# Ordering constraints handed to the kernel's own issue-order model, and cross-engine edges for buffer reuse

A Trainium2 kernel in Tile, reviewed for correctness before it was run.

## The reference

~~~python
import math
import jax, jax.numpy as jnp
from jax import lax
import numpy as np
D_MODEL = 1024
BATCH = 1
SEQ = 256
DEPTH = 2
D_MIX = D_MODEL
GLA_HEADS = 4
GLA_DV = 64
GLA_DK = GLA_DV // 2
GLA_GATE_RANK = 16
GLA_TAU = 16.0
GLA_CHUNK = 64
CONV_CH = D_MIX // 4
CONV_WIDTH = 31
SWA_Q_HEADS = 8
SWA_KV_HEADS = 2
SWA_HEAD_DIM = 64
SWA_WINDOW = 128
SWA_BLOCK = 128
D_FF = 2816
RMS_EPS = 1e-6
LN_EPS = 1e-5
kernel_name = "hybrid_gla_conformer_swa_macaron"
def _in_proj_widths():
    return [
        GLA_HEADS * GLA_DK,
        GLA_HEADS * GLA_DK,
        GLA_HEADS * GLA_DV,
        GLA_HEADS * GLA_DV,
        GLA_GATE_RANK,
        CONV_CH,
        CONV_CH,
        SWA_Q_HEADS * SWA_HEAD_DIM,
        SWA_KV_HEADS * SWA_HEAD_DIM,
        SWA_KV_HEADS * SWA_HEAD_DIM,
    ]
def rmsnorm(x, g):
    x32 = x.astype(jnp.float32)
    y = x32 * lax.rsqrt(jnp.mean(x32 * x32, axis=-1, keepdims=True) + RMS_EPS)
    return (y * g.astype(jnp.float32)).astype(x.dtype)
def swiglu_ffn(h, w_gate, w_up, w_down):
    return (jax.nn.silu(h @ w_gate) * (h @ w_up)) @ w_down
def gla_group(q, k, v, glog, r, norm_g):
    B, S, H, DK = q.shape
    DV = v.shape[-1]
    C = GLA_CHUNK
    N = S // C
    f32 = jnp.float32
    def chunks(t):
        return t.astype(f32).reshape(B, N, C, H, t.shape[-1]).transpose(1, 0, 3, 2, 4)
    qc = chunks(q) * (DK ** -0.5)
    kc = chunks(k)
    vc = chunks(v)
    bc = jnp.cumsum(chunks(glog), axis=3)
    causal = jnp.tril(jnp.ones((C, C), dtype=bool))[:, :, None]
    def step(state, inp):
        qn, kn, vn, bn = inp
        diff = bn[:, :, :, None, :] - bn[:, :, None, :, :]
        decay = jnp.where(causal, jnp.exp(jnp.where(causal, diff, 0.0)), 0.0)
        attn = jnp.einsum('bhid,bhjd,bhijd->bhij', qn, kn, decay)
        o = jnp.einsum('bhij,bhjv->bhiv', attn, vn) \
            + jnp.einsum('bhid,bhdv->bhiv', qn * jnp.exp(bn), state)
        b_last = bn[:, :, -1:, :]
        state = jnp.exp(b_last[:, :, 0, :])[..., None] * state \
            + jnp.einsum('bhjd,bhjv->bhdv', kn * jnp.exp(b_last - bn), vn)
        return state, o
    s0 = jnp.zeros((B, H, DK, DV), f32)
    _, o = lax.scan(step, s0, (qc, kc, vc, bc))
    o = o.transpose(1, 0, 3, 2, 4).reshape(B, S, H, DV)
    o = o * lax.rsqrt(jnp.mean(o * o, axis=-1, keepdims=True) + RMS_EPS) * norm_g.astype(f32)
    o = o.reshape(B, S, H * DV) * jax.nn.silu(r.astype(f32))
    return o.astype(q.dtype)
def conv_group(a, g, conv_w, conv_b, ln_g, ln_b):
    u = a * jax.nn.sigmoid(g)
    y = lax.conv_general_dilated(
        u, conv_w[:, None, :].astype(u.dtype), window_strides=(1,),
        padding=[(CONV_WIDTH - 1, 0)], dimension_numbers=('NWC', 'WIO', 'NWC'),
        feature_group_count=CONV_CH) + conv_b
    y32 = y.astype(jnp.float32)
    mu = jnp.mean(y32, axis=-1, keepdims=True)
    var = jnp.mean(jnp.square(y32 - mu), axis=-1, keepdims=True)
    y32 = (y32 - mu) * lax.rsqrt(var + LN_EPS) * ln_g.astype(jnp.float32) + ln_b.astype(jnp.float32)
    return jax.nn.silu(y32).astype(a.dtype)
def swa_group(q, k, v, sinks):
    B, S, _ = q.shape
    BLK, HKV, DH = SWA_BLOCK, SWA_KV_HEADS, SWA_HEAD_DIM
    G = SWA_Q_HEADS // HKV
    nb = S // BLK
    qb = q.reshape(B, nb, BLK, HKV, G, DH)
    kb = k.reshape(B, nb, BLK, HKV, DH)
    vb = v.reshape(B, nb, BLK, HKV, DH)
    def with_prev(t):
        prev = jnp.pad(t, ((0, 0), (1, 0), (0, 0), (0, 0), (0, 0)))[:, :-1]
        return jnp.concatenate([prev, t], axis=2)
    kk, vv = with_prev(kb), with_prev(vb)
    s = jnp.einsum('bnqhgd,bnkhd->bnhgqk', qb, kk).astype(jnp.float32) * (DH ** -0.5)
    qi = jnp.arange(BLK)[:, None]
    kj = jnp.arange(2 * BLK)[None, :]
    dist = qi - kj + BLK
    blk = jnp.arange(nb)[:, None, None]
    valid = (dist >= 0) & (dist < SWA_WINDOW) & ((blk > 0) | (kj >= BLK))
    slopes = jnp.exp2(-8.0 * (jnp.arange(SWA_Q_HEADS, dtype=jnp.float32) + 1.0) / SWA_Q_HEADS)
    slopes = slopes.reshape(HKV, G)
    s = s - slopes[:, :, None, None] * dist.astype(jnp.float32)
    s = jnp.where(valid[None, :, None, None], s, -jnp.inf)
    sink = jnp.broadcast_to(sinks.astype(jnp.float32).reshape(HKV, G)[None, None, :, :, None, None],
                            s.shape[:-1] + (1,))
    p = jax.nn.softmax(jnp.concatenate([s, sink], axis=-1), axis=-1)[..., :-1]
    o = jnp.einsum('bnhgqk,bnkhd->bnqhgd', p.astype(v.dtype), vv)
    return o.reshape(B, S, SWA_Q_HEADS * DH)
def hybrid_mixer(h, w_in, gla_w_gate2, gla_b_gate, gla_norm_g, conv_w, conv_b,
                 conv_ln_g, conv_ln_b, swa_sinks, w_out):
    B, S, _ = h.shape
    p = h @ w_in
    offsets = np.cumsum(_in_proj_widths())[:-1].tolist()
    gq, gk, gv, gr, glr, ca, cg, sq, sk, sv = jnp.split(p, offsets, axis=-1)
    glog = jax.nn.log_sigmoid((glr @ gla_w_gate2 + gla_b_gate).astype(jnp.float32)) / GLA_TAU
    o_gla = gla_group(gq.reshape(B, S, GLA_HEADS, GLA_DK), gk.reshape(B, S, GLA_HEADS, GLA_DK),
                      gv.reshape(B, S, GLA_HEADS, GLA_DV), glog.reshape(B, S, GLA_HEADS, GLA_DK),
                      gr, gla_norm_g)
    o_conv = conv_group(ca, cg, conv_w, conv_b, conv_ln_g, conv_ln_b)
    o_swa = swa_group(sq, sk, sv, swa_sinks)
    return jnp.concatenate([o_gla, o_conv, o_swa], axis=-1) @ w_out
def setup_inputs(seed: int = 0) -> dict:
    key = jax.random.key(seed)
    ks = jax.random.split(key, 16)
    f32 = jnp.float32
    d_in = sum(_in_proj_widths())
    nrm = lambda k, shape, scale: jax.random.normal(k, shape, f32) * scale
    return {
        "x": jax.random.normal(ks[0], (BATCH, SEQ, D_MODEL), f32),
        "norm_g": 1.0 + nrm(ks[1], (DEPTH, 6, D_MODEL), 0.05),
        "ffn_w_gate": nrm(ks[2], (DEPTH, 2, D_MODEL, D_FF), D_MODEL ** -0.5),
        "ffn_w_up": nrm(ks[3], (DEPTH, 2, D_MODEL, D_FF), D_MODEL ** -0.5),
        "ffn_w_down": nrm(ks[4], (DEPTH, 2, D_FF, D_MODEL), D_FF ** -0.5),
        "w_in": nrm(ks[5], (DEPTH, D_MODEL, d_in), D_MODEL ** -0.5),
        "gla_w_gate2": nrm(ks[6], (DEPTH, GLA_GATE_RANK, GLA_HEADS * GLA_DK), GLA_GATE_RANK ** -0.5),
        "gla_b_gate": nrm(ks[7], (DEPTH, GLA_HEADS * GLA_DK), 0.1),
        "gla_norm_g": 1.0 + nrm(ks[8], (DEPTH, GLA_HEADS, GLA_DV), 0.05),
        "conv_w": nrm(ks[9], (DEPTH, CONV_WIDTH, CONV_CH), CONV_WIDTH ** -0.5),
        "conv_b": nrm(ks[10], (DEPTH, CONV_CH), 0.02),
        "conv_ln_g": 1.0 + nrm(ks[11], (DEPTH, CONV_CH), 0.05),
        "conv_ln_b": nrm(ks[12], (DEPTH, CONV_CH), 0.02),
        "swa_sinks": nrm(ks[13], (DEPTH, SWA_Q_HEADS), 0.5),
        "w_out": nrm(ks[14], (DEPTH, D_MIX, D_MODEL), D_MIX ** -0.5),
    }
def reference(x, norm_g, ffn_w_gate, ffn_w_up, ffn_w_down, w_in, gla_w_gate2, gla_b_gate,
              gla_norm_g, conv_w, conv_b, conv_ln_g, conv_ln_b, swa_sinks, w_out):
    for l in range(DEPTH):
        g = norm_g[l]
        h = swiglu_ffn(rmsnorm(x, g[0]), ffn_w_gate[l, 0], ffn_w_up[l, 0], ffn_w_down[l, 0])
        x = x + 0.5 * rmsnorm(h, g[1])
        h = hybrid_mixer(rmsnorm(x, g[2]), w_in[l], gla_w_gate2[l], gla_b_gate[l], gla_norm_g[l],
                         conv_w[l], conv_b[l], conv_ln_g[l], conv_ln_b[l], swa_sinks[l], w_out[l])
        x = x + rmsnorm(h, g[3])
        h = swiglu_ffn(rmsnorm(x, g[4]), ffn_w_gate[l, 1], ffn_w_up[l, 1], ffn_w_down[l, 1])
        x = x + 0.5 * rmsnorm(h, g[5])
    return x
_drawn_inputs = setup_inputs
def setup_inputs(seed=0):
    import zlib
    import numpy as np
    out = dict(_drawn_inputs(seed))
    spreads = {}
    factors = {'conv_ln_b': 4.034}
    for name, (base, spread) in spreads.items():
        noise = np.random.default_rng([zlib.crc32(name.encode()), seed]).standard_normal(out[name].shape)
        drawn = base * np.exp(spread * noise) if base else spread * noise
        out[name] = __import__('jax').numpy.asarray(drawn.astype(out[name].dtype))
    for name, factor in factors.items():
        out[name] = (out[name] * factor).astype(out[name].dtype)
    return out
~~~

## The kernel before

This version deadlocked:

~~~text
DeadlockException: Deadlock detected!
Tile tr_21_127 (needed by I-128, InstMatmult from kernel.py::234) is waiting for a slot of tag 'tr' of pool 'pa' (bufs=2); all of that tag's slots are held by tr_20_114, tr_3_83.
Tile raw_39_174 (needed by I-177, InstDMACopy from kernel.py::136) is waiting for a slot of tag 'raw' of pool 'wp' (bufs=4); all of that tag's slots are held by raw_27_149, raw_30_155, raw_33_162, raw_36_168.
If the tiles on a line above must be live at the same time, raise bufs= for their tag or give some of them another tag.
  line 1029, in kernel: with tile.TileContext(nc) as tc:
~~~

Parts that the change does not touch are left out, as marked.

~~~python
from contextlib import ExitStack
import concourse.bass as bass
import concourse.tile as tile
from concourse import mybir
from concourse._compat import with_exitstack
F32 = mybir.dt.float32
F32R = mybir.dt.float32r
U8 = mybir.dt.uint8
BF16 = mybir.dt.bfloat16
AF = mybir.ActivationFunctionType
ALU = mybir.AluOpType
AX = mybir.AxisListType
PSUM = bass.MemoryType.PSUM
P = 128
D = 1024
S = 256
T = S // P
KT = D // P
DEPTH = 2
D_FF = 2816
CHUNKS = [384, 512, 512, 512, 512, 384]
RMS_EPS = 1e-6
LN_EPS = 1e-5
TAPS = 31
WIN = 2064
C_ID = 0
C_HM = 128
C_M1 = 132
C_DIST = 260
C_M64 = 516
C_M16 = 644
C_M4 = 772
C_KEEP = C_DIST
C_SUM = 900
E_SETS = [(s_, R) for s_, rs in ((16, (1, 2, 3)), (4, (1, 2, 3)), (1, (1, 2, 3, 4))) for R in rs]
E_OFF = [sum(P // 4 * r for _, r in E_SETS[:v]) for v in range(len(E_SETS) + 1)]
E_L = E_OFF[-1]
E_16, E_4, E_B = E_L + P, E_L + P + 96, E_L + P + 192
E_N = E_B + P
C_N = C_SUM + E_N
@with_exitstack
def trunk_kernel(
    ctx: ExitStack,
    tc: tile.TileContext,
    x_d, norm_g, w_gate, w_up, w_down, w_in, w2_d, bg_d, gng_d, cw_d, cb_d,
    lng_d, lnb_d, sink_d, w_out, cst_d, out_d,
):
    nc = tc.nc
    V, G, A, PE = nc.vector, nc.gpsimd, nc.scalar, nc.tensor
    cp = ctx.enter_context(tc.tile_pool(name="cp", bufs=1))
    wp = ctx.enter_context(tc.tile_pool(name="wp", bufs=1))
    ap = ctx.enter_context(tc.tile_pool(name="ap", bufs=1))
    mp = ctx.enter_context(tc.tile_pool(name="mp", bufs=1))
    sp = ctx.enter_context(tc.tile_pool(name="sp", bufs=2))
    pa = ctx.enter_context(tc.tile_pool(name="pa", bufs=2, space=PSUM))
# ... lines 56 to 59 left out
    def ps_tile(tag):
        return pa.tile([P, 512], F32, tag=tag, name=nm(tag), bufs=2)
    A.preload_act_table_set("silu_and_others")
    xs = []
    for t in range(T):
        xt = ap.tile([P, D], F32, tag=f"x{t}", name=nm("x"))
# ... lines 66 to 68 left out
    cst = cp.tile([P, C_KEEP], F32, tag="cst", name="cst")
    A.dma_start(out=cst[:, 0:P], in_=cst_d[:, 0:P])
    grow = mp.tile([96, P], F32, tag="sc", name="grow", bufs=2)
# ... lines 72 to 74 left out
    DSPLIT = 2
    EARLY = 2
    def ffn_units(l, f):
        first = {}
        offs = [sum(CHUNKS[:c]) for c in range(len(CHUNKS) + 1)]
        def cols(nme, src, c):
            first[(nme, c)] = len(units)
            for kp in range(KT // 2):
                units.append((
                    src[l, f, kp * 256:(kp + 1) * 256, offs[c]:offs[c + 1]].rearrange("(k p) n -> p k n", p=P),
                    2, CHUNKS[c], "f"))
        def down(c, i0, i1):
            for i in range(i0, i1):
                first[("d", c, i)] = len(units)
                r = offs[c] + i * P
                units.append((w_down[l, f, r:r + P, :].rearrange("(k p) n -> p k n", p=P), 1, D, "f"))
        nch = len(CHUNKS)
        for c in range(nch):
            cols("g", w_gate, c)
# ... lines 94 to 98 left out
        down(nch - 1, 0, CHUNKS[nch - 1] // P)
        return first
    ORDER = "ckqba"
    GROUPS = [dict(c=("c", 784, 512), k=("k", 1808, 256), q=("q", 1296, 512), b=("b", 392, 392), a=("a", 0, 392))[n] for n in ORDER]
    PT = ['gu', 'ga', 'gu', 'ga', 'gu']
    WO_TAG = ('gu', 'sa')
    SCRIPT = ("c0 k0 c1 T016 k1 q0 S00 S01 T08 q1 O00 T010 O01 S11 S10 b0 G0 O10 R0 b1 G1 O11 R1 T0108"
              " Y0 Y1 a0 T016 Z1 Z0 K0 a1 L0 K1 P0 W03 L1 W01 P1 W01 C0 W11 W03 A0 W11 C1 T04 W16")
    WO_ORDER = [4, 5, 6, 7, 2, 3, 0, 1]
    def mix_units(l):
        first = {}
        for nme, off, w in GROUPS:
            first[nme] = len(units)
            for kp in range(KT // 2):
                units.append((
                    w_in[l, kp * 256:(kp + 1) * 256, off:off + w].rearrange("(k p) n -> p k n", p=P),
                    2, w, "m"))
        first["o"] = len(units)
        for kt in WO_ORDER:
            units.append((
                w_out[l, kt * P:(kt + 1) * P, :].rearrange("(k p) n -> p k n", p=P),
                1, D, "m"))
        return first
    plan = []
    for l in range(DEPTH):
        plan.append((ffn_units(l, 0), mix_units(l), ffn_units(l, 1)))
    NB = 8
    RAW = 4
    split = {}
    state = {"emitted": 0, "released": 0, "m": 0}
    def emit_unit(i):
        src, nk, w, kind = units[i]
        raw = wp.tile([P, 1024], F32, tag="raw", name=nm("raw"), bufs=RAW)
        hi = wp.tile([P, 1024], F32R, tag="hi", name=nm("hi"), bufs=NB)
        lo = wp.tile([P, 1024], F32R, tag="lo", name=nm("lo"), bufs=NB)
# ... lines 134 to 141 left out
        if kind == "m":
            state["m"] += 1
            if (state["m"] - 1) % 28 >= 8 and state["m"] % 2 != 0:
                eng = G
        eng.tensor_tensor(out=lo[:, :n], in0=raw[:, :n], in1=hi[:, :n].bitcast(F32), op=ALU.subtract)
        split[i] = (hi[:, :n].rearrange("p (k n) -> p k n", k=nk),
                    lo[:, :n].rearrange("p (k n) -> p k n", k=nk))
    def top_up():
        while state["emitted"] < len(units) and state["emitted"] - state["released"] < NB:
            emit_unit(state["emitted"])
            state["emitted"] += 1
    def done(n):
        state["released"] += n
        top_up()
    def mm3(out, xh, xl, wh, wl, start, stop):
        PE.matmul(out=out, lhsT=xh, rhs=wh, start=start, stop=False)
        PE.matmul(out=out, lhsT=xh, rhs=wl, start=False, stop=False)
        PE.matmul(out=out, lhsT=xl, rhs=wh, start=False, stop=stop)
    gT = cp.tile([P, 96], F32, tag="gT", name="gT")
    pg = ps_tile("tr")
    PE.transpose(out=pg[:, :96], in_=grow, identity=ident[:96, :96])
    V.tensor_copy(out=gT, in_=pg[:, :96])
    w2 = cp.tile([17, DEPTH, P], F32, tag="w2", name="w2")
    sums = cp.tile([P, E_N], F32R, tag="sums", name="sums")
    snk = cp.tile([P, DEPTH, 8], F32, tag="snk", name="snk")
    cwT = cp.tile([P, DEPTH, 2, 32], F32, tag="cwT", name="cwT")
    mhalf = cp.tile([P, 4], F32, tag="mhalf", name="mhalf")
    G.memset(mhalf, -0.5)
    one = cp.tile([P, 1], F32, tag="one", name="one")
    alibi = cp.tile([P, 8, S], BF16, tag="alibi", name="alibi")
    masks = cp.tile([P, 3, P], U8, tag="masks", name="masks")
    kbd = cp.tile([P, 2, 2, S], F32, tag="kbd", name="kbd")
    upad = cp.tile([P, 2, TAPS - 1 + S], F32, tag="upad", name="upad")
    kk = cp.tile([P, 11, P], F32, tag="kk", name="kk")
    def bcast(dst, src):
        A.dma_start(out=dst, in_=src.partition_broadcast(P))
    def late_setup():
        with tc.issue_after(state["silu"].ins):
            late_setup_body()
    def late_setup_body():
        late[0]()
        A.dma_start(out=cst[:, P:C_KEEP], in_=cst_d[:, P:C_KEEP])
        tb = mp.tile([P, C_SUM - C_KEEP], F32, tag="sc", name="tb", bufs=2)
        A.dma_start(out=tb, in_=cst_d[:, C_KEEP:C_SUM])
        for h in range(8):
            G.tensor_scalar(out=alibi[:, h, :], in0=tb[:, 0:S], scalar1=-(2.0 ** -(h + 1)), scalar2=None, op0=ALU.mult)
        G.tensor_copy(out=masks.rearrange("p m n -> p (m n)"), in_=tb[:, S:S + 3 * P])
        A.dma_start(out=w2[:16], in_=w2_d.rearrange("l r n -> r l n"))
        A.dma_start(out=w2[16:17], in_=bg_d.rearrange("(o l) n -> o l n", o=1))
        for o in range(0, E_N, 576):
            ts = mp.tile([P, 576], F32, tag="sc", name=nm("ts"), bufs=2)
            A.dma_start(out=ts, in_=cst_d[:, C_SUM + o:C_SUM + o + 576])
            V.tensor_copy(out=sums[:, o:o + 576], in_=ts)
        cwr = mp.tile([32, DEPTH, 256], F32, tag="sc", name="cwr", bufs=2)
        A.dma_start(out=cwr[:TAPS], in_=cw_d.rearrange("l k c -> k l c"))
        A.dma_start(out=cwr[TAPS:TAPS + 1], in_=cb_d.rearrange("(o l) c -> o l c", o=1))
        bcast(snk, sink_d)
        pc = ps_tile("tr")
        for l in range(DEPTH):
            for c in range(2):
                j = l * 2 + c
                PE.transpose(out=pc[:, j * 32:(j + 1) * 32], in_=cwr[:, l, c * P:(c + 1) * P], identity=ident[:32, :32])
        V.tensor_copy(out=cwT.rearrange("p l c k -> p (l c k)"), in_=pc[:, :P])
        G.memset(one, 1.0)
        G.memset(kbd, 0.0)
        G.memset(upad, 0.0)
        G.memset(kk, 0.0)
    def gpost_load(l, n):
        g = ap.tile([P, D], F32, tag="gpost", name=nm("gpost"))
        nc.sync.dma_start(out=g, in_=norm_g[l, n].partition_broadcast(P))
        return g
    def rstd_of(ss, m=1.0):
        r = sp.tile([P, 1], F32, tag="rstd", name=nm("rstd"), bufs=8)
        v = sp.tile([P, 1], F32, tag="var", name=nm("var"), bufs=2)
# ... lines 216 to 218 left out
    def sumsq(halves, m=1.0):
        ss = sp.tile([P, 2], F32, tag="ss", name=nm("ss"), bufs=4)
        for h, src in enumerate(halves):
            junk = sp.tile([P, 512], F32, tag="junk", name=nm("junk"), bufs=1)
            A.activation(out=junk, in_=src, func=AF.Square, scale=m / 32.0, accum_out=ss[:, h:h + 1])
        return ss
    def pre(t, l, n):
        x = xs[t]
        r = rstd_of(sumsq([x[:, 0:512], x[:, 512:1024]])) if (t, l, n) != (0, 0, 0) else None
        hi = [ap.tile([P, P], F32R, tag=f"xh{t}_{k}", name=nm("xh")) for k in range(KT)]
        lo = [ap.tile([P, P], F32R, tag=f"xl{t}_{k}", name=nm("xl")) for k in range(KT)]
# ... lines 230 to 246 left out
    def post(t, acc, g, m):
        r = rstd_of(sumsq([acc[0], acc[1]], m), m * m)
        ys = []
        for h in range(2):
            y = ap.tile([P, 512], F32, tag="h", name=nm("y"), bufs=2)
# ... lines 252 to 256 left out
    def ffn(first, xT, after, setup=None):
# ... lines 258 to 262 left out
        def mm_tile(ps, u0, kps, t, w):
            hi, lo, _ = xT[t]
            for kp in kps:
                wh, wl = split[u0 + kp]
# ... lines 267 to 269 left out
        def act(t, w, pg_, pu_):
            r = xT[t][2]
            sg = ap.tile([P, 512], F32, tag="sg", name=nm("sg"), bufs=2)
            state["silu"] = A.activation(out=sg[:, :w], in_=pg_[:, :w], func=AF.Silu, scale=r)
            return sg
        def hh(t, w, sg, pu_):
            r = xT[t][2]
            h = ap.tile([P, 512], F32, tag="h", name=nm("h"), bufs=2)
            V.scalar_tensor_tensor(out=h[:, :w], in0=pu_[:, :w], scalar=r, in1=sg[:, :w], op0=ALU.mult, op1=ALU.mult)
            return h
        def tr(c, t, w, h):
# ... lines 281 to 284 left out
            hi = ap.tile([P, 4, P], F32R, tag=f"hh{t}", name=nm("hh"), bufs=2)
            lo = ap.tile([P, 4, P], F32R, tag=f"hl{t}", name=nm("hl"), bufs=2)
# ... lines 287 to 289 left out
            hTs[(c, t)] = (hi, lo)
        nch = len(CHUNKS)
        def down_t(c, t):
            hi, lo = hTs[(c, t)]
# ... lines 294 to 297 left out
            for i, h in ih:
                wh, wl = split[first[("d", c, i)]]
                mm3(acc[t][h], hi[:, i, :], lo[:, i, :], wh[:, 0, h * 512:(h + 1) * 512],
                    wl[:, 0, h * 512:(h + 1) * 512], c == 0 and i == 0, last and i == n - 1)
        def down(c, i0, i1):
            for i in range(i0, i1):
                wh, wl = split[first[("d", c, i)]]
                for t in range(T):
                    hi, lo = hTs[(c, t)]
                    for h in range(2):
                        mm3(acc[t][h], hi[:, i, :], lo[:, i, :], wh[:, 0, h * 512:(h + 1) * 512],
                            wl[:, 0, h * 512:(h + 1) * 512], c == 0 and i == 0, False)
                done(1)
        for c, w in enumerate(CHUNKS):
            ug, uu = first[("g", c)], first[("u", c)]
            if c == 0:
                for t in range(T):
# ... lines 315 to 320 left out
                    if t == 0:
                        xT[1] = xT[1]()
                    sg = act(t, w, pg_, pu_)
                    for kp in range(4):
# ... lines 325 to 333 left out
                        mm_tile(pgs[t], ug, [kp], t, w)
                    done(1)
                sgs = [act(t, w, pgs[t], None) for t in range(T)]
                if c == 1 and setup is not None:
                    setup()
                n = EARLY if c == nch - 1 else CHUNKS[c - 1] // P
                down(c - 1, 0, n // DSPLIT)
                pus = [ps_tile("gu") for _ in range(T)]
                for kp in range(4):
                    for t in range(T):
                        mm_tile(pus[t], uu, [kp], t, w)
                    done(1)
                hs = [hh(t, w, sgs[t], pus[t]) for t in range(T)]
                down(c - 1, n // DSPLIT, n)
                for t in range(T):
                    tr(c, t, w, hs[t])
        for t in range(T):
            for c in (nch - 2, nch - 1):
                down_t(c, t)
                if t == T - 1:
                    done(CHUNKS[c] // P - (EARLY if c == nch - 2 else 0))
            if t == 0:
                x0 = after(t, acc[t])
        return [x0, lambda: after(1, acc[1])]
    def sigm(out, in_, scale):
        A.activation(out=out, in_=in_, func=AF.Exp, scale=scale)
        A.activation(out=out, in_=out, func=AF.Ln, bias=one)
        A.activation(out=out, in_=out, func=AF.Exp, scale=-1.0)
    def mixer(l, first, xT, after):
        with tc.issue_after(state["silu"].ins):
            ld = A.preload_act_table_set("natural_log_exp_and_others")
        with tc.issue_after(ld.ins):
            return mixer_body(l, first, xT, after)
    def mixer_body(l, first, xT, after):
        gng = mp.tile([P, 256], F32, tag="gng", name=nm("gng"))
        bcast(gng, gng_d[l].rearrange("h d -> (h d)"))
        lng = mp.tile([P, 256], F32, tag="lng", name=nm("lng"))
        bcast(lng, lng_d[l])
        lnb = mp.tile([P, 256], F32, tag="lnb", name=nm("lnb"))
        bcast(lnb, lnb_d[l])
        nr = {}
        def neg(t):
            nr[t] = sp.tile([P, 1], F32, tag="nr", name=nm("nr"), bufs=2)
            G.tensor_scalar(out=nr[t], in0=xT[t][2], scalar1=-1.0, scalar2=None, op0=ALU.mult)
        neg(0)
        def proj(nme, t, w, last):
            ps = ps_tile(PT[ORDER.index(nme)])
            hi, lo, _ = xT[t]
            for kp in range(4):
                wh, wl = split[first[nme] + kp]
                for i in range(2):
                    k = kp * 2 + i
                    mm3(ps[:, :w], hi[k], lo[k], wh[:, i, :], wl[:, i, :], k == 0, k == KT - 1)
                if last:
                    done(1)
            return ps
        oh = [[ap.tile([P, 4, P], F32R, tag=f"hh{t}", name=nm("oh"), bufs=2) for _ in range(2)] for t in range(T)]
        ol = [[ap.tile([P, 4, P], F32R, tag=f"hl{t}", name=nm("ol"), bufs=2) for _ in range(2)] for t in range(T)]
        def cat_T(t, ks, cat, ps):
            n = len(ks)
            hf, k0 = ks[0] // 4, ks[0] % 4
            for i in range(n):
                PE.transpose(out=ps[:, i * P:(i + 1) * P], in_=cat[:, i * P:(i + 1) * P], identity=ident)
            pv = ps[:, :n * P].rearrange("p (k n) -> p k n", k=n)
            hi, lo = oh[t][hf][:, k0:k0 + n, :], ol[t][hf][:, k0:k0 + n, :]
            A.copy(out=hi, in_=pv)
            V.tensor_tensor(out=lo, in0=pv, in1=hi.bitcast(F32), op=ALU.subtract)
        def tmp(ring, w=256, parts=P):
            r = mp.tile([P, 256], F32, tag=f"t{ring}", name=nm(f"t{ring}"), bufs={"c": 3, "g": 4, "s": 3}[ring])
            return r[:parts, :w]
        v_ = [mp.tile([P, 256], F32, tag=f"gv{t}", name=nm("gv")) for t in range(T)]
        gr = [mp.tile([P, 256], F32, tag=f"gr{t}", name=nm("gr")) for t in range(T)]
        glr = [mp.tile([P, 17], F32, tag=f"glr{t}", name=nm("glr")) for t in range(T)]
        for t in range(T):
            G.memset(glr[t][:, 16:17], 1.0)
        qk = [mp.tile([P, 256], F32, tag=f"qk{t}", name=nm("qk")) for t in range(T)]
        def conv_in(t, ps):
            sg = tmp("c")
            sigm(sg, ps[:, 256:512], nr[t])
            u = tmp("c")
            V.scalar_tensor_tensor(out=u, in0=ps[:, 0:256], scalar=xT[t][2], in1=sg, op0=ALU.mult, op1=ALU.mult)
            pt = ps_tile("tr")
            for c in range(2):
# ... lines 417 to 419 left out
        def ev_b(t, ps):
            r = xT[t][2]
            A.activation(out=v_[t][:, 136:256], in_=ps[:, 0:120], func=AF.Copy, scale=r)
            A.activation(out=gr[t], in_=ps[:, 120:376], func=AF.Copy, scale=r)
            A.activation(out=glr[t][:, 0:16], in_=ps[:, 376:392], func=AF.Copy, scale=r)
        def gate_r(t):
            sr = tmp("g")
            sigm(sr, gr[t], -1.0)
            G.tensor_tensor(out=gr[t], in0=sr, in1=gr[t], op=ALU.mult)
            G.tensor_tensor(out=gr[t], in0=gr[t], in1=gng, op=ALU.mult)
        def ev_a(t, ps):
            r = xT[t][2]
            A.activation(out=qk[t], in_=ps[:, 0:256], func=AF.Copy, scale=r)
            A.activation(out=v_[t][:, 0:136], in_=ps[:, 256:392], func=AF.Copy, scale=r)
        kx = mp.tile([P, 2, P], F32, tag="kx", name=nm("kx"))
        def gla_gate(t):
# ... lines 436 to 447 left out
            zh = mp.tile([P, P], F32R, tag="zh", name=nm("zh"))
            zl = mp.tile([P, P], F32R, tag="zl", name=nm("zl"))
            A.copy(out=zh, in_=zm)
            V.tensor_tensor(out=zl, in0=zm, in1=zh.bitcast(F32), op=ALU.subtract)
            E = mp.tile([P, E_N], F32, tag="E", name=nm("E"), bufs=2)
            for o in range(0, E_N, 512):
                n = min(512, E_N - o)
                pe_ = ps_tile("ga")
                PE.matmul(out=pe_[:, :n], lhsT=zh, rhs=sums[:, o:o + n], start=True, stop=False)
                PE.matmul(out=pe_[:, :n], lhsT=zl, rhs=sums[:, o:o + n], start=False, stop=True)
                A.activation(out=E[:, o:o + n], in_=pe_[:, :n], func=AF.Exp, scale=1.0 / 16.0)
            return E, E[:, E_B:E_B + P]
        def gla_qk(t, E, eb):
# ... lines 461 to 478 left out
            qh = ap.tile([P, 512], F32, tag="h", name=nm("qh"), bufs=2).rearrange("p (h n) -> p h n", h=4)
            for h in range(4):
                A.activation(out=qh[:, h, :], in_=qT, func=AF.Copy, scale=hm[:, h:h + 1])
            q16 = mp.tile([P, 4, 2, 48], F32, tag="q16", name=nm("q16"))
            q4 = mp.tile([P, 4, 8, 12], F32, tag="q4", name=nm("q4"))
            q64 = ap.tile([P, 512], F32, tag="h", name=nm("q64"), bufs=2).rearrange("p (h n) -> p h n", h=4)
# ... lines 485 to 493 left out
        def gla_lev(t, qh, q16, q4, q64):
            at = ap.tile([P, 512], F32, tag="sg", name=nm("at"), bufs=2).rearrange("p (h n) -> p h n", h=4)
# ... lines 496 to 517 left out
        def gla_out(t, at, q64):
            src = [(at, v_[t])]
            if t == 1:
                a2 = ap.tile([P, 512], F32, tag="sg", name=nm("at2"), bufs=2).rearrange("p (h n) -> p h n", h=4)
# ... lines 522 to 528 left out
            for h in range(4):
                for j, (a_, vv) in enumerate(src):
                    PE.matmul(out=po[:, h * 64:(h + 1) * 64], lhsT=a_[:, h, :], rhs=vv[:, h * 64:(h + 1) * 64],
                              start=j == 0, stop=j == len(src) - 1)
            og = tmp("g")
            A.copy(out=og, in_=po[:, :256])
            sq = tmp("g")
            A.activation(out=sq, in_=og, func=AF.Square, scale=0.125)
            s4 = sp.tile([P, 4], F32, tag="s4", name=nm("s4"))
            V.tensor_reduce(out=s4, in_=sq.rearrange("p (h d) -> p h d", h=4), axis=AX.X, op=ALU.add)
            G.tensor_scalar(out=s4, in0=s4, scalar1=RMS_EPS, scalar2=None, op0=ALU.add)
            r4 = sp.tile([P, 4], F32, tag="r4", name=nm("r4"))
# ... lines 541 to 545 left out
        yt = sp.tile([P, 512], F32, tag="junk", name=nm("cy"), bufs=1)
# ... lines 547 to 570 left out
        def some_taps(n):
            for _ in range(min(n, len(taps))):
                taps.pop(0)()
        def conv_out(t, y):
# ... lines 575 to 577 left out
            st = sp.tile([P, 6], F32, tag="bst", name=nm("bst"))
            V.bn_stats(out=st, in_=py[:, :256])
            mv = sp.tile([P, 2], F32, tag="bmv", name=nm("bmv"))
            V.bn_aggr(out=mv, in_=st)
            rs = sp.tile([P, 1], F32, tag="brs", name=nm("brs"))
            G.tensor_scalar(out=rs, in0=mv[:, 1:2], scalar1=LN_EPS, scalar2=None, op0=ALU.add)
            G.tensor_tensor(out=rs, in0=rs, in1=mhalf[:, 0:1], op=ALU.pow)
            nmr = sp.tile([P, 1], F32, tag="nmr", name=nm("nmr"))
            G.tensor_scalar(out=nmr, in0=mv[:, 0:1], scalar1=rs, scalar2=-1.0, op0=ALU.mult, op1=ALU.mult)
            yn = tmp("c")
            A.activation(out=yn, in_=py[:, :256], func=AF.Identity, scale=rs, bias=nmr)
            V.tensor_tensor(out=yn, in0=yn, in1=lng, op=ALU.mult)
            V.tensor_tensor(out=yn, in0=yn, in1=lnb, op=ALU.add)
            sy = tmp("c")
            sigm(sy, yn, -1.0)
            V.tensor_tensor(out=yn, in0=yn, in1=sy, op=ALU.mult)
            return yn
        sv = [mp.tile([P, P], F32, tag=f"sv{t}", name=nm("sv")) for t in range(T)]
        def kv_in(t, ps):
            r = xT[t][2]
            kd = tmp("s").rearrange("p (g r d) -> p g r d", g=2, r=2)
            A.activation(out=kd, in_=ps[:, 0:P].rearrange("p (g d) -> p g d", g=2).unsqueeze(2).to_broadcast([P, 2, 2, 64]),
# ... lines 600 to 607 left out
        def swa_q(t, ps):
            q = mp.tile([P, 512], F32, tag="pT", name=nm("sq"), bufs=2)
            A.activation(out=q, in_=ps, func=AF.Copy, scale=xT[t][2])
            pt = ps_tile("sa")
            for p_ in range(4):
                PE.transpose(out=pt[:, p_ * P:(p_ + 1) * P], in_=q[:, p_ * P:(p_ + 1) * P], identity=ident)
            qp = mp.tile([P, 4, P], F32, tag="qp", name=nm("qp"))
            A.activation(out=qp, in_=pt.rearrange("p (a n) -> p a n", a=4), func=AF.Copy, scale=0.125)
            return qp
        def swa_scores(t, g, qp):
            W = P * (t + 1)
            if t == 0:
                sc = ap.tile([P, 512], F32, tag="sg", name=nm("sc"), bufs=2).rearrange("p (h n) -> p h n", h=4)
            else:
                sc = mp.tile([P, 4, W], F32, tag="sc", name=nm("sc"), bufs=2)
            sk = snk[:, l, 4 * g:4 * g + 4]
            mx = sp.tile([P, 4], F32, tag="mx", name=nm("mx"), bufs=4)
# ... lines 625 to 633 left out
            es = sp.tile([P, 4], F32, tag="es", name=nm("es"), bufs=4)
# ... lines 635 to 637 left out
            ls = sp.tile([P, 4], F32, tag="ls", name=nm("ls"), bufs=4)
# ... lines 639 to 641 left out
            rl = sp.tile([P, 4], F32, tag="rl", name=nm("rl"), bufs=4)
            V.reciprocal(out=rl, in_=ls)
            return sc, rl
        def swa_out(t, g, sc, rl):
            nk = t + 1
            pT = []
            for kb in range(nk):
# ... lines 649 to 651 left out
                pt_ = mp.tile([P, 4, P], F32, tag="pT", name=nm("pT"), bufs=2)
# ... lines 653 to 667 left out
        def wo(t, i0, n):
            if t not in accs:
                accs[t] = [ps_tile(WO_TAG[t]) for _ in range(2)]
            for i in range(i0, i0 + n):
                kt = WO_ORDER[i]
                wh, wl = split[first["o"] + i]
                for h in range(2):
                    mm3(accs[t][h], oh[t][kt // 4][:, kt % 4, :], ol[t][kt // 4][:, kt % 4, :], wh[:, 0, h * 512:(h + 1) * 512],
# ... lines 676 to 679 left out
        def run(op):
            f, t = op[0], int(op[1])
            g = int(op[2:]) if len(op) > 2 else 0
            if f in ORDER:
                ps = proj(f, t, dict(c=512, k=256, q=512, b=392, a=392)[f], t == T - 1)
                if f == ORDER[0] and t == 0:
                    xT[1] = xT[1]()
                    neg(1)
                if f == "q":
# ... lines 689 to 716 left out
            elif f == "A":
                x0[t] = after(t, accs[t])
        wn, x0 = [0, 0], {}
        for op in SCRIPT.split():
            run(op)
        return [x0[0], lambda: after(1, accs[1])]
    late = []
    xT = [pre(0, 0, 0), lambda: pre(1, 0, 0)]
    top_up()
    for l in range(DEPTH):
        fa, fm, fb = plan[l]
        def step(n, half, nn):
            gp = []
            def load():
                gp.append(gpost_load(l, n))
            if (l, n) != (0, 1):
                load()
            else:
                late.append(load)
            def after(t, acc):
                post(t, acc, gp[0], 2.0 if half else 1.0)
                if nn is not None:
                    return pre(t, *nn)
                for h in range(2):
                    nc.sync.dma_start(out=out_d[t * P:(t + 1) * P, h * 512:(h + 1) * 512],
                                      in_=xs[t][:, h * 512:(h + 1) * 512])
            return after
        xT = ffn(fa, xT, step(1, True, (l, 2)), late_setup if l == 0 else None)
        xT = mixer(l, fm, xT, step(3, False, (l, 4)))
        xT = ffn(fb, xT, step(5, True, (l + 1, 0) if l < DEPTH - 1 else None))
    xT[1]()
    arrange(tc)
LAT = {("PE", "Activation"): .04, ("PE", "DVE"): .04, ("DVE", "PE"): .055, ("Activation", "PE"): .055,
       ("DMA", "PE"): .06, ("DVE", "Pool"): .08, ("Activation", "Pool"): .08, ("DMA", "Pool"): .08}
PIPE = .165
class Acc:
    def __init__(self, a):
        b = a.bass_ap
        t = b.tensor
        self.tile = t if type(t).__name__ == "Tile" else None
        self.pat = [tuple(q) for q in b.ap]
        self.n = 1
        for _, q in self.pat[1:]:
            self.n *= q
        self.bytes = self.pat[0][1] * self.n * 4
        if self.tile is None:
            return
        row = 1
        for q in t.shape[1:]:
            row *= q
        self.r = "float32r" in str(b.dtype)
        self.psum = bass.MemoryType.PSUM in str(t.space)
        self.p0, self.c0 = b.offset // row, b.offset % row
        self.p1 = self.p0 + self.pat[0][1]
        self.c1 = self.c0 + 1 + sum((q - 1) * s for s, q in self.pat[1:])
    def meets(self, o):
        return self.p0 < o.p1 and o.p0 < self.p1 and self.c0 < o.c1 and o.c0 < self.c1
    def holds(self, o):
        return self.p0 <= o.p0 and self.p1 >= o.p1 and self.c0 <= o.c0 and self.c1 >= o.c1
class Op:
    def __init__(self, k, i):
# ... lines 778 to 780 left out
        pick = lambda q: [Acc(a) for a in q if getattr(a, "bass_ap", None) is not None]
        self.all_r, self.all_w = pick(i.ins), pick(i.outs)
        self.r = [a for a in self.all_r if a.tile is not None]
        self.w = [a for a in self.all_w if a.tile is not None]
# ... lines 785 to 787 left out
        self.dma = self.op == "DMACopy"
        self.pre, self.tiles = {}, []
        self.cost()
    def cost(self):
# ... lines 792 to 794 left out
        e, op = self.eng, self.op
        self.after = 0.
        if self.dma:
            self.busy, self.after = (.37 if e == "SP" else .45), None
            self.bytes = max(a.bytes for a in self.all_r + self.all_w)
            return
        if e == "PE":
# ... lines 802 to 806 left out
            else:
                b = 2 * max(2 * n / 2400, s * .112 / 128)
            self.busy, self.after = b, b + PIPE
        elif e == "Activation":
            if op == "LoadActFuncSet":
                self.busy = self.after = 1.28
                return
            t = .158 + .00083 * n if psum else .195 + .00084 * n
            if op == "Activation":
                t += .095 * min(one, 2) - (.02 if one == 0 else 0)
            self.busy, self.after = t - .10, t
            if len(self.w) == 2:
                self.busy, self.after = t + .09, t + .19
        elif e == "DVE":
            two = len([a for a in self.r if a.n > 1]) > 1
            if op == "BNStats":
                t = .42
# ... lines 824 to 829 left out
            else:
                t = (.205 if op == "ISA" else .145) + .00105 * max(n, 1)
            self.busy, self.after = t - .085, t
            if op == "ISA":
                self.busy, self.after = t + .03, t + .08
        elif e == "Pool":
            if op == "Memset":
# ... lines 837 to 841 left out
            else:
                t = .24 + .001 * n
            self.busy, self.after = t + .078, t
        else:
            self.busy = 0.
def order_of_issue(ops):
    seen, psum_last = {}, {}
    tables = dict(kind=None, load=None, now=[], before=[])
    tile, tags = {}, {}
    for o in ops:
        for a in o.r:
            for p, b, wr in seen.get(a.tile.name, ()):
                if wr and p is not o and a.meets(b):
                    o.pre[p.k] = True
        for a in o.w:
            for p, b, wr in seen.get(a.tile.name, ()):
                if p is not o and a.meets(b):
                    o.pre[p.k] = True
        for a in o.w:
            h = [x for x in seen.get(a.tile.name, ()) if not a.holds(x[1])]
            seen[a.tile.name] = h + [(o, a, True)]
        for a in o.r:
            seen.setdefault(a.tile.name, []).append((o, a, False))
        if o.eng == "PE":
            t = o.w[0].tile.name
            if t in psum_last:
                o.pre.setdefault(psum_last[t].k, False)
            psum_last[t] = o
        if o.op == "LoadActFuncSet":
            for p in tables["now"]:
                o.pre.setdefault(p.k, False)
            tables["load"] = o
        kind = "s" if o.func == "Silu" else "e" if o.func in ("Exp", "Ln") else None
        if kind:
            if kind != tables["kind"]:
                tables.update(kind=kind, before=tables["now"], now=[])
            for p in tables["before"] + ([tables["load"]] if tables["load"] else []):
                o.pre.setdefault(p.k, False)
            tables["now"].append(o)
        for a in o.r + o.w:
            t = a.tile
            if t.name not in tile:
                own = tags.setdefault(t.tag, dict(slots=[None] * t.tag_meta.bufs, next=0, n=0))
                tile[t.name] = dict(tag=own, i=own["n"], left=0, end=0., slot=None)
                own["n"] += 1
            if t.name not in o.tiles:
                o.tiles.append(t.name)
                tile[t.name]["left"] += 1
    n = len(ops)
    post = [[] for _ in ops]
    wait = [len(o.pre) for o in ops]
    for o in ops:
        for p, data in o.pre.items():
            post[p].append((o.k, data))
    engs = ("PE", "Activation", "DVE", "Pool", "SP", "X")
    ready = {e: [] for e in engs}
    for o in ops:
        if not wait[o.k]:
            ready[o.eng].append(o.k)
    at, free, out, known = [0.] * n, dict.fromkeys(engs, 0.), {e: [] for e in engs}, {}
    landed = 0.
    first = []
    def room(o):
        when = 0.
# ... lines 906 to 917 left out
    for _ in range(n):
        for e in engs:
            if e not in known:
                c = None
                for k in ready[e]:
                    when = room(ops[k])
                    if when is None:
                        continue
# ... lines 926 to 931 left out
        start, k = min(c for c in known.values() if c is not None)
        o = ops[k]
        end = start + (o.after or 0.)
        if o.dma:
            landed = end = max(start + 3.5, landed + o.bytes / 390e3)
# ... lines 937 to 940 left out
        for name in o.tiles:
            t = tile[name]
            tag = t["tag"]
            if t["slot"] is None:
                _, t["slot"] = min((0. if s is None else tile[s]["end"], j) for j, s in enumerate(tag["slots"])
                                   if s is None or not tile[s]["left"])
                tag["slots"][t["slot"]] = name
                if tag["next"]:
                    first.append((o, tag["opened"]))
                tag["opened"] = o
                tag["next"] += 1
                dirty.update(engs)
            t["left"] -= 1
            t["end"] = max(t["end"], end)
            if not t["left"]:
                dirty.update(engs)
        for q, data in post[k]:
            p = ops[q]
            if p.eng == o.eng == "PE" or not data:
                r = start + (o.busy if p.eng == o.eng else 0.)
            else:
                r = end + (.03 if p.eng == o.eng and not o.dma else LAT.get(("DMA" if o.dma else o.eng, p.eng), .04))
            at[q] = max(at[q], r)
            wait[q] -= 1
            if not wait[q]:
                l = ready[p.eng]
                j = len(l)
                while j and l[j - 1] > q:
                    j -= 1
                l.insert(j, q)
                dirty.add(p.eng)
        for e in dirty:
            known.pop(e, None)
    return out, first
def arrange(tc):
    ops = [Op(k, i) for k, i in enumerate(tc.nc.cur_bb.bb.instructions)]
    out, first = order_of_issue(ops)
    info = mybir.DependencyInfo(mybir.DependencyClass.NoSync, mybir.DependencyReason.DATA)
    for e in ("PE", "Activation", "DVE", "Pool", "SP"):
        for a, b in zip(out[e], out[e][1:]):
            tc.add_manual_dep(b.i, a.i.name, info, reason="order of issue")
    for b, a in []:
        if a.eng != b.eng:
            tc.add_manual_dep(b.i, a.i.name, info, reason="order of buffers")
_INS = ['x', 'norm_g', 'ffn_w_gate', 'ffn_w_up', 'ffn_w_down', 'w_in', 'gla_w_gate2', 'gla_b_gate', 'gla_norm_g',
        'conv_w', 'conv_b', 'conv_ln_g', 'conv_ln_b', 'swa_sinks', 'w_out']
def _constants():
    import numpy as np
    c = np.zeros((P, C_N), np.float32)
    c[:, C_ID:C_ID + P] = np.eye(P)
    q = np.arange(P)[:, None]
    kj = np.arange(2 * P)[None, :]
    dist = q - kj + P
    c[:, C_DIST:C_DIST + 2 * P] = np.where((dist >= 0) & (dist < 128), dist, 1e38)
    j = np.arange(P)[:, None]
    i = np.arange(P)[None, :]
    c[:, C_M64:C_M64 + P] = j // 64 < i // 64
    c[:, C_M16:C_M16 + P] = (j // 64 == i // 64) & (j // 16 < i // 16)
    c[:, C_M4:C_M4 + P] = (j // 16 == i // 16) & (j // 4 < i // 4)
    c[:, C_M1:C_M1 + P] = (j // 4 == i // 4) & (j <= i)
    tau = np.arange(P)
    m = c[:, C_SUM:C_SUM + E_N]
    for v, (s_, R) in enumerate(E_SETS):
        n = s_ * R
        for g in range(P // (4 * s_)):
            for k in range(n):
                m[:, E_OFF[v] + g * n + k] = (tau > 4 * s_ * g + k) & (tau < 4 * s_ * g + n)
    for k in range(P):
        m[:, E_L + k] = (tau > k) & (tau // 64 == k // 64)
        m[:, E_B + k] = (tau <= k) & (tau // 64 == k // 64)
    for s_, o in ((16, E_16), (4, E_4)):
# ... lines 1012 to 1015 left out
def kernel(**inputs):
    import numpy as _np
    import concourse.bacc as _bacc
    from concourse.bass_utils import run_bass_kernel_spmd as _run
    nc = _bacc.Bacc("TRN2", target_bir_lowering=False, num_devices=1)
    arrays, args = {}, []
    named = {n: _np.ascontiguousarray(inputs[n]) for n in _INS}
    named["x"] = named["x"].reshape(S, D)
    named["constants"] = _constants()
    for name, a in named.items():
        arrays[f"in_{name}_dram"] = a
        args.append(nc.dram_tensor(f"in_{name}_dram", a.shape, mybir.dt.from_np(a.dtype), kind="ExternalInput").ap())
    out = nc.dram_tensor("out_0_dram", (S, D), F32, kind="ExternalOutput").ap()
    with tile.TileContext(nc) as tc:
        trunk_kernel(tc, *args, out)
    r = _run(nc, [arrays], core_ids=[0])
    return r.results[0]["out_0_dram"].reshape(1, S, D)
~~~

## The change

The kernel computes its own issue order for every engine in `order_of_issue` and pins it with NoSync edges in `arrange`. Constraints that were drawn directly by `tc.issue_after` are now collected in `held` as name pairs and entered into the model before it chooses an order, so the pinned order already honours them. In the mixer only the three broadcast loads stay tied to the table load, and table-sensitive activations are ordered by the model's own table rule. The list `first` is now drawn as edges, so tiles of one tag are opened across engines in the modelled order.

~~~diff
--- before.py
+++ after.py
@@ -1,5 +1,5 @@
-from contextlib import ExitStack
+from contextlib import ExitStack, contextmanager
 import concourse.bass as bass
 import concourse.tile as tile
 from concourse import mybir
 from concourse._compat import with_exitstack
@@ -174,10 +174,16 @@
     upad = cp.tile([P, 2, TAPS - 1 + S], F32, tag="upad", name="upad")
     kk = cp.tile([P, 11, P], F32, tag="kk", name="kk")
     def bcast(dst, src):
         A.dma_start(out=dst, in_=src.partition_broadcast(P))
+    held = []
+    @contextmanager
+    def issue_after(ins):
+        old = len(nc.cur_bb.bb.instructions)
+        yield
+        held.extend((i.name, ins.name) for i in list(nc.cur_bb.bb.instructions)[old:] if i.engine == ins.engine)
     def late_setup():
-        with tc.issue_after(state["silu"].ins):
+        with issue_after(state["silu"].ins):
             late_setup_body()
     def late_setup_body():
         late[0]()
         A.dma_start(out=cst[:, P:C_KEEP], in_=cst_d[:, P:C_KEEP])
@@ -359,19 +365,18 @@
         A.activation(out=out, in_=in_, func=AF.Exp, scale=scale)
         A.activation(out=out, in_=out, func=AF.Ln, bias=one)
         A.activation(out=out, in_=out, func=AF.Exp, scale=-1.0)
     def mixer(l, first, xT, after):
-        with tc.issue_after(state["silu"].ins):
-            ld = A.preload_act_table_set("natural_log_exp_and_others")
-        with tc.issue_after(ld.ins):
-            return mixer_body(l, first, xT, after)
-    def mixer_body(l, first, xT, after):
+        ld = A.preload_act_table_set("natural_log_exp_and_others")
+        return mixer_body(l, first, xT, after, ld)
+    def mixer_body(l, first, xT, after, ld):
         gng = mp.tile([P, 256], F32, tag="gng", name=nm("gng"))
-        bcast(gng, gng_d[l].rearrange("h d -> (h d)"))
         lng = mp.tile([P, 256], F32, tag="lng", name=nm("lng"))
-        bcast(lng, lng_d[l])
         lnb = mp.tile([P, 256], F32, tag="lnb", name=nm("lnb"))
-        bcast(lnb, lnb_d[l])
+        with issue_after(ld.ins):
+            bcast(gng, gng_d[l].rearrange("h d -> (h d)"))
+            bcast(lng, lng_d[l])
+            bcast(lnb, lnb_d[l])
         nr = {}
         def neg(t):
             nr[t] = sp.tile([P, 1], F32, tag="nr", name=nm("nr"), bufs=2)
             G.tensor_scalar(out=nr[t], in0=xT[t][2], scalar1=-1.0, scalar2=None, op0=ALU.mult)
@@ -744,9 +749,9 @@
         xT = ffn(fa, xT, step(1, True, (l, 2)), late_setup if l == 0 else None)
         xT = mixer(l, fm, xT, step(3, False, (l, 4)))
         xT = ffn(fb, xT, step(5, True, (l + 1, 0) if l < DEPTH - 1 else None))
     xT[1]()
-    arrange(tc)
+    arrange(tc, held)
 LAT = {("PE", "Activation"): .04, ("PE", "DVE"): .04, ("DVE", "PE"): .055, ("Activation", "PE"): .055,
        ("DMA", "PE"): .06, ("DVE", "Pool"): .08, ("Activation", "Pool"): .08, ("DMA", "Pool"): .08}
 PIPE = .165
 class Acc:
@@ -971,16 +976,19 @@
                 dirty.add(p.eng)
         for e in dirty:
             known.pop(e, None)
     return out, first
-def arrange(tc):
+def arrange(tc, held):
     ops = [Op(k, i) for k, i in enumerate(tc.nc.cur_bb.bb.instructions)]
+    index = {o.i.name: o for o in ops}
+    for late, early in held:
+        index[late].pre.setdefault(index[early].k, False)
     out, first = order_of_issue(ops)
     info = mybir.DependencyInfo(mybir.DependencyClass.NoSync, mybir.DependencyReason.DATA)
     for e in ("PE", "Activation", "DVE", "Pool", "SP"):
         for a, b in zip(out[e], out[e][1:]):
             tc.add_manual_dep(b.i, a.i.name, info, reason="order of issue")
-    for b, a in []:
+    for b, a in first:
         if a.eng != b.eng:
             tc.add_manual_dep(b.i, a.i.name, info, reason="order of buffers")
 _INS = ['x', 'norm_g', 'ffn_w_gate', 'ffn_w_up', 'ffn_w_down', 'w_in', 'gla_w_gate2', 'gla_b_gate', 'gla_norm_g',
         'conv_w', 'conv_b', 'conv_ln_g', 'conv_ln_b', 'swa_sinks', 'w_out']
~~~

## The check

The check is the build for the chip, then a run in the instruction-level simulator with its race detector on. The run must end, and the outputs must be finite and agree with the reference within bounds. The ways it can end:

A. it passes
B. a data race: two accesses to the same memory (SBUF, PSUM or DRAM) that nothing orders, a PSUM bank conflict among them
C. a semaphore race: a wait that different increments can meet, or an increment or clear that is not ordered with a wait and can change what the wait sees
D. deadlock or hang: instructions wait on each other for ever, whether the build finds the cycle, the simulator stops, or the run times out
E. NaN or inf turns up in an output or on the way
F. wrong values: finite, but they differ from the reference by more than the check allows
G. a read of memory that was never written or still holds another tile's data, or an access out of bounds
H. the build refuses the kernel: no space, an operand or instruction that the hardware rules do not allow, or a check of the builder such as low-precision accumulation
I. the chip stops the program with an error

## The review, before the run

**Why the old version stalled.** The A-queue loads of `late_setup_body` (`cst[:, P:C_KEEP]`, `tb`, `w2`) have almost no predecessors, so the model could place them near time zero on Activation. `tc.issue_after(state["silu"].ins)` separately demanded that they follow a Silu of chunk 1. Together with the chain drawn by `zip(out[e], out[e][1:])`, that makes a cycle on Activation. The report fits: `tr_20` waits for evacuation and four `raw` tiles wait for their split, both early work. The mixer had the same conflict, because every Activation instruction of its body was tied to `ld`.

**Held edges.** `issue_after` records `len(instructions)` before the block and keeps later instructions with `i.engine == ins.engine`. `arrange` then runs `index[late].pre.setdefault(index[early].k, False)` before `order_of_issue` computes `wait = [len(o.pre) for o in ops]`, so the counts include them. A later data dependence may upgrade the entry to True, which is harmless. Every pair points backwards in program order, so these edges add no cycle. The gpost load in `late[0]()` is on sync and is filtered out, as before.

**Table order.** `ld` lost its explicit edge to the last Silu. The model replaces it: a `LoadActFuncSet` takes all of `tables["now"]`, which holds the Silus at that point. Each Exp or Ln then waits for `tables["before"]` and `tables["load"]`. Silus of the next FFN wait for all Exps and Lns. Copy, Square and Identity may now precede `ld`. They are filler functions, which the Trainium skill's ScalarE page describes as present in every set, so this is safe.

**Can the model get stuck?** Take the earliest unissued op in program order. Its predecessors are issued, and all earlier tiles of its tag are open. It finds a slot whenever plain program order fits the buffers. The unit accounting (`NB = 8`, `RAW = 4`, `done` before `emit_unit`) keeps that true. The earlier version also got through `arrange` and failed only at scheduling.

**Can the scheduler get stuck?** Take the earliest unscheduled op in the modelled order. Its engine predecessors are scheduled. A later tile of its tag cannot have taken its slot: same-engine openers are chained, and cross-engine openers are tied by `for b, a in first`. So a slot is free, provided the framework has no dependence the model lacks.

**Least trusted place.** `Acc.meets` compares partition and column boxes, while the framework serialises PSUM accesses by bank. The model adds PE-to-PE order through `psum_last` but no order for disjoint-column pairs of PE with ACT or DVE, nor for ACT and DVE reads. A reversed pair could still form a cycle.
- `conv_in`: Exp reads columns 256:512, and DVE reads 0:256 only after `sg`; same direction.
- `post`: DVE's update of `xs` needs `r`, which comes from the ACT sums; its multiply of `acc` by `g` does not.
- `conv_out`: ACT needs `rs`, which comes from `bn_stats`.
- `cat_T`: DVE needs `hi`.
- `ev_a`, `ev_b`: ACT only.

Parts of `gla_qk`, `gla_lev` and `kv_in` are not shown, so this is not fully closed.

**Races.** Manual edges are NoSync and affect order only. Semaphores still come from tracked accesses and slot releases. One doubt is a NoSync edge on an adjacent same-engine pair that also carries data, such as Exp then Ln in `sigm`; it must not weaken the real dependence.

**Accumulation.** Each PSUM tile is one full bank of 512 fp32. PE order within a tile is preserved, so the `start` flags keep their meaning. Four tags with two buffers make eight banks, unchanged.

**Memory and numerics.** Tile shapes, buffer counts and arithmetic are unchanged. Memsets of `kbd`, `upad`, `kk` and `one` stay before their readers as tracked writes. `gng`, `lng` and `lnb` are still written before use, and their second-layer slots wait for the first layer's last read.

**Python.** `contextmanager` is imported, `held` is defined before `late_setup` runs, and the `mixer_body` signature matches its call.

Chances: A 66%, B 5%, C 1%, D 20%, E 1%, F 2%, G 2%, H 2%, I 1%.

Forecast: A

## The result

The version passed the check. It also gave the right result on a Trainium2 chip.

## Why

**The failure before.** The numbers in the tile names rise with creation, so they give code order. `tr_3` fits the tile `pg`. After it, `pre(0, 0, 0)` names eight `xh` and eight `xl` tiles, numbers 4 to 19, so `tr_20` and `tr_21` belong to that call. Line 234 of the report lies in `pre`.

In code order the holders `tr_3` and `tr_20` come before the waiter `tr_21`. The holders `raw_27` to `raw_36` come before the waiter `raw_39`. In these two tags no later tile had taken an earlier tile's slot. The holders' remaining users, such as `V.tensor_copy(out=gT, in_=pg[:, :96])` for `pg`, never got scheduled.

That fits two sets of order edges that contradict each other. `tc.issue_after(state["silu"].ins)` put the Activation-queue loads of `late_setup_body` behind a Silu. `order_of_issue` did not know of that edge, so it was free to place those loads earlier. `for a, b in zip(out[e], out[e][1:])` then pinned its choice. A load pinned both before and after the same Silu blocks Activation, and the engines that depend on it follow. The report does not print the cycle, so this remains the likeliest reading.

**Why the order edges now agree.** `index[late].pre.setdefault(index[early].k, False)` runs before `out, first = order_of_issue(ops)`. The wait counts are taken from `o.pre`, so the model cannot place a held load before its Silu or before `ld`. Each held pair points backwards in program order. Entered into `pre` after the call, the pairs would have had no effect on the order. Drawn as edges beside an order chosen without them, as `tc.issue_after` did, they could have brought the conflict back.

**Cross-engine buffer edges.** `first.append((o, tag["opened"]))` records an opener and the opener before it on the same tag, in the model's pick order. The engine chains follow the same pick order. All manual edges therefore run along one total order and cannot form a cycle among themselves.

**Activation tables.** Dropping the edge from `ld` to the last Silu is covered by `for p in tables["now"]: o.pre.setdefault(p.k, False)`. Each Exp and Ln then waits for `tables["before"]` and `tables["load"]`. Without the load in that list, an Exp could have been ordered ahead of the preload.

**The broadcast loads.** `gng`, `lng` and `lnb` keep their tie to `ld` through `with issue_after(ld.ins):`. The rest of the mixer's Activation work no longer hangs on `ld` as a block; its Exps and Lns still wait for `ld` through the table rule.

**Data and accumulation.** Shapes, tags, buffer counts and arithmetic are the same. Each `ps_tile` is 512 fp32 wide, which is one bank, and `psum_last` keeps the PE writes to a tile in program order. The `start` flags therefore still come first in their groups. The manual edges are NoSync, so the semaphores still come from tracked accesses. The run with the race detector on found nothing.

**What is not settled.** Four ordering edits arrived together: the held pairs, the narrower tie in the mixer, the dropped edge from `ld` to the last Silu, and the edges from `first`. None was run without the others. The order of holders and waiters suggests that the `first` edges were not the cure for this report. Whether the build needs them was not run. The model compares column boxes in `meets`, while the framework tracks PSUM by bank. The pass shows only that this order did not hit that difference.

## On a chip

The Trainium skill's PSUM page says that two engines on one PSUM bank and quadrant at once raise an error and spoil data on silicon, reads against reads included. The check counts a PSUM bank conflict that nothing orders as a race, and it passed. The result states that the chip gave the right answer, which agrees with that. How well the times in `LAT` and `cost` match the chip rests on nothing shown.

## The review in hindsight

The forecast was right. The deciding step was the pair of arguments on the earliest unissued op and the earliest unscheduled op, together with the remark that every held pair "points backwards in program order". They gave the reason to expect that neither the model nor the scheduler would stick, provided that the framework has no dependence the model lacks.

Two flaws are real. The review explained the stall but did not compare holders with waiters. Every holder precedes its waiter in code order, which speaks against a slot taken over by a later tile and separates the held pairs from the `first` edges.

It also wrote that "Copy, Square and Identity" are filler functions present in every table set. The page names relu, copy, identity and abs, not Square. The sounder ground is the page's statement that a back-end pass puts a load before every activation that needs one.

The doubt about bank tracking against column boxes was fair and was marked as not fully closed.

## What to carry to other kernels

When a kernel pins its own issue order, every other ordering constraint should enter the model before the order is chosen; an edge added beside the model can contradict the pinned chain. In a deadlock report, put holders and waiters in code order first. Holders that come earlier than the waiter speak against a slot taken by a later tile; check next whether those tiles must be live together in too few buffers, or whether an engine that should release them is blocked.
